# A change to a kernel

A Trainium2 kernel in Tile. Each change is traced through the code before it is run; then its result is given, and at the end why.

## The inputs

From the reference program:

~~~python
D_MODEL = 1024
BATCH = 1
SEQ = 1024
DEPTH = 1
N_BRANCH = 4
BRANCH_W = D_MODEL // 2
RW_N = 64
RW_H = BRANCH_W // RW_N
RW_DECAY_RANK = 64
RW_A_RANK = 64
RW_GN_EPS = 64e-5
RW_SHIFT_W = 3 * BRANCH_W + RW_DECAY_RANK + RW_A_RANK
GLA_H = 4
GLA_DV = BRANCH_W // GLA_H
GLA_DK = GLA_DV // 2
GLA_GATE_RANK = 16
GLA_LOGIT_NORM = 16.0
GLA_CHUNK = 32
ML_H = 4
ML_DV = BRANCH_W // ML_H
ML_DQK = ML_DV // 2
ML_CONV = 4
ML_CHUNK = 64
STAB_INIT = -1e30
HG_H = 4
HG_DK = BRANCH_W // HG_H
HG_DV = BRANCH_W // HG_H
HG_CHUNK = 32
NORM_EPS = 1e-6
COL_SIZES = (
    RW_SHIFT_W, BRANCH_W,
    GLA_H * GLA_DK, GLA_H * GLA_DK, BRANCH_W, GLA_GATE_RANK, BRANCH_W,
    2 * ML_H * ML_DQK, BRANCH_W, ML_H, ML_H, BRANCH_W,
    HG_H * HG_DK, HG_H * HG_DK, BRANCH_W, BRANCH_W,
    N_BRANCH * D_MODEL,
)
N_COLS = sum(COL_SIZES)
kernel_name = 'hybrid_rwkv7_gla_mlstm_hgrn2_gated_merge'
_first_inputs = setup_inputs
_narrow_inputs = setup_inputs
~~~

The reference program's inputs, by name, type and shape:

~~~text
x: float32 [1, 1024, 1024]
c: float32 [1, 1024]
norm_g: float32 [1, 1024]
ada_w: float32 [1, 1024, 3072]
ada_b: float32 [1, 3072]
w_in: float32 [1, 1024, 11416]
rw_mu: float32 [1, 1664]
rw_w0: float32 [1, 512]
rw_w_up: float32 [1, 64, 512]
rw_a0: float32 [1, 512]
rw_a_up: float32 [1, 64, 512]
rw_k_k: float32 [1, 512]
rw_k_a: float32 [1, 512]
rw_r_k: float32 [1, 512]
rw_ln_g: float32 [1, 512]
rw_ln_b: float32 [1, 512]
gla_gk_up: float32 [1, 16, 256]
gla_gk_b: float32 [1, 256]
gla_norm_g: float32 [1, 512]
ml_conv_w: float32 [1, 4, 512]
ml_i_b: float32 [1, 4]
ml_f_b: float32 [1, 4]
ml_norm_g: float32 [1, 512]
hg_lb_logits: float32 [1, 512]
hg_norm_g: float32 [1, 512]
w_branch: float32 [1, 4, 512, 1024]
w_out: float32 [1, 1024, 1024]
final_g: float32 [1024]
~~~

## The kernel

This version passes the check below. Parts that the changes do not touch are left out, as marked.

~~~python
import math
from contextlib import ExitStack
import concourse.bass as bass
import concourse.tile as tile
from concourse import mybir
from concourse._compat import with_exitstack
from concourse.masks import make_identity
F32 = mybir.dt.float32
F32R = mybir.dt.float32r
U32 = mybir.dt.uint32
AF = mybir.ActivationFunctionType
ALU = mybir.AluOpType
AX = mybir.AxisListType
PSUM = bass.MemoryType.PSUM
DRAM = bass.MemoryType.DRAM
P = 128
T = 1024
D = 1024
NH = 2
HT = T // NH
QT = T // 4
KC = D // P
BLK = P * P + P
BW = 512
KAPPA = math.exp(-0.5)
C_RW, C_RWZ = 0, 1664
C_GQ, C_GK, C_GV, C_GC, C_GZ = 2176, 2432, 2688, 3200, 3216
C_MQK, C_MV, C_MI, C_MF, C_MZ = 3728, 4240, 4752, 4756, 4760
C_HQ, C_HF, C_HI, C_HZ = 5272, 5784, 6296, 6808
C_MERGE = 7320
class Hybrid:
    def __init__(self, ctx, tc, ins, out, y_dram):
        self.ctx, self.tc, self.nc = ctx, tc, tc.nc
        self.i, self.out, self.y = ins, out, y_dram
        self.cp = ctx.enter_context(tc.tile_pool(name="const", bufs=1))
        self.wp = ctx.enter_context(tc.tile_pool(name="wts", bufs=2))
        self.ps = ctx.enter_context(tc.tile_pool(name="psum", bufs=1, space=PSUM))
        self.up = ctx.enter_context(tc.tile_pool(name="upool", bufs=1))
        self.n = 0
        self.dr = ctx.enter_context(tc.tile_pool(name="dram", bufs=1, space=DRAM))
    def nm(self, s):
        self.n += 1
        return f"{s}_{self.n}"
    def bank(self, tag, bufs, cols=512):
        return self.ps.tile([P, cols], F32, tag=tag, bufs=bufs, name=self.nm(tag))
    def pj(self):
        return self.bank("pj", 2)
    def iv(self):
        return self.bank("iv", 2)
    def sc(self):
        return self.bank("sc", 2)
    def yw(self):
        return self.bank("yw", 2)
    def h(self, s="h", cols=260):
        return self.wk.tile([P, cols], F32, tag=f"h{cols}", bufs=self.bufs[f"h{cols}"], name=self.nm(s))
    def e(self, s):
        return self.wk.tile([P, HT], F32, tag="e", bufs=self.bufs["e"], name=self.nm(s))
    def hin(self, s, tag="in"):
        return self.wk.tile([P, HT], F32, tag=tag, bufs=self.bufs[tag], name=self.nm(s))
    def pcol(self, name, i=0):
        o = self.prow[name] + i
        return self.PT[:, o : o + 1]
    def consts(self):
        nc, cp = self.nc, self.cp
        self.ident = cp.tile([P, P], F32, name="ident")
        make_identity(nc, self.ident[:])
        i = self.i
        rows = [
            ("c", i["c"], 8), ("norm_g", i["norm_g"], 8), ("ada_b", i["ada_b"], 24),
            ("mu", i["rw_mu"], 13), ("w0", i["rw_w0"], 4), ("a0", i["rw_a0"], 4),
            ("k_k", i["rw_k_k"], 4), ("k_a", i["rw_k_a"], 4), ("r_k", i["rw_r_k"], 4),
            ("ln_g", i["rw_ln_g"], 4), ("ln_b", i["rw_ln_b"], 4), ("gk_b", i["gla_gk_b"], 2),
            ("gla_g", i["gla_norm_g"], 4), ("ml_g", i["ml_norm_g"], 4), ("hg_g", i["hg_norm_g"], 4),
            ("lb", i["hg_lb_logits"], 4), ("conv", i["ml_conv_w"], 16),
        ]
        pr = cp.tile([P, P], F32, name="prow")
        nc.gpsimd.memset(pr[:], 0.0)
        self.prow, o = {}, 0
        for name, ap, n in rows:
            self.prow[name] = o
            if name == "conv":
                src = ap[0].rearrange("k (n p) -> (k n) p", p=P)
            else:
                src = ap.rearrange("a (n p) -> (a n) p", p=P)
            nc.gpsimd.dma_start(pr[o : o + n, :], src)
            o += n
        ps = self.iv()
        nc.tensor.transpose(ps[:, :P], pr[:], self.ident[:])
        self.PT = cp.tile([P, P], F32, name="PT")
        nc.vector.tensor_copy(self.PT[:], ps[:, :P])
        self.bo2 = cp.tile([P, 2], F32, name="bo2")
        nc.gpsimd.memset(self.bo2[:], 0.0)
        nc.gpsimd.memset(self.bo2[0:64, 0:1], 1.0)
        nc.gpsimd.memset(self.bo2[64:128, 1:2], 1.0)
        self.nhalf = cp.tile([P, 8], F32, name="nhalf")
        nc.vector.memset(self.nhalf[:], -0.5)
        PT, pr_ = self.PT, self.prow
        self.DV = cp.tile([P, 72], F32, name="DV")
        self.dv, o = {}, 0
        for name, src, n, s, b in (
            ("omm", "mu", 13, -1.0, 1.0), ("hw0", "w0", 4, 0.5, 0.0), ("ha0", "a0", 4, 0.5, 0.0),
            ("hka", "k_a", 4, 0.5, 0.0), ("omhka", "k_a", 4, -0.5, 1.0), ("hlg", "ln_g", 4, 0.25, 0.0),
            ("hlb", "ln_b", 4, 0.25, 0.0), ("hgla", "gla_g", 4, 0.25, 0.0), ("hml", "ml_g", 4, 0.25, 0.0),
            ("hhg", "hg_g", 4, 0.25, 0.0), ("conv", "conv", 16, 1.0, 0.0),
        ):
            q = pr_[src]
            nc.vector.tensor_scalar(self.DV[:, o : o + n], PT[:, q : q + n], s, b, ALU.mult, ALU.add)
            self.dv[name] = o
            if name == "conv":
                for tap in range(4):
                    v = self.DV[:, o + 4 * tap + 2 : o + 4 * tap + 4]
                    nc.vector.tensor_scalar_mul(v, v, 1.0 / 32)
            o += n
    def dcol(self, name, i=0):
        o = self.dv[name] + i
        return self.DV[:, o : o + 1]
    def make_u(self, first):
        nc, i = self.nc, self.i
        self.uh = [self.up.tile([P, KC, HT], F32R, name=f"uh{h}") for h in range(NH)]
        self.ul = [self.up.tile([P, KC, HT], F32R, name=f"ul{h}") for h in range(NH)]
        self.ada = self.cp.tile([P, 24], F32, name="ada")
        self.cond = self.cp.tile([P, 8], F32, name="cond")
        self.one = self.cp.tile([P, 1], F32, name="one")
        nc.vector.memset(self.one[:], 1.0)
        with self.tc.tile_pool(name="setup", bufs=1) as sp:
            xt = []
            for t in range(8):
                x = sp.tile([P, D], F32, name=f"x{t}")
                nc.sync.dma_start(x[:], i["x"][0, t * P : (t + 1) * P, :])
                xt.append(x)
            self.consts()
            aw = []
            for j in range(KC):
                w = sp.tile([P, KC, 2, P], F32, tag="adaw", bufs=4, name=f"adaw{j}")
                for s in range(2):
                    c0 = s * D + j * P
                    nc.sync.dma_start(w[:, :, s, :], i["ada_w"][0, :, c0 : c0 + P].rearrange("(k p) c -> p k c", p=P))
                aw.append(w)
                if j == 1:
                    ws = [self.wload([(0, self.win(c0))]) for c0 in first]
            ss = sp.tile([P, 8], F32, name="ss")
            rs = sp.tile([P, 8], F32, name="rs")
            xT = [sp.tile([P, HT], F32, name=f"xT{j}") for j in range(2 * KC)]
            for h in range(NH):
                for t in range(4 * h, 4 * h + 4):
                    sq = sp.tile([P, D], F32, tag="sq", bufs=2, name=f"sq{t}")
                    nc.scalar.activation(sq[:], xt[t][:], AF.Square, accum_out=ss[:, t : t + 1])
                    nc.gpsimd.tensor_scalar(rs[:, t : t + 1], ss[:, t : t + 1], 1.0 / D, 1e-6, ALU.mult, ALU.add)
                    nc.gpsimd.tensor_tensor(rs[:, t : t + 1], rs[:, t : t + 1], self.nhalf[:, 0:1], ALU.pow)
                    nc.vector.tensor_scalar_mul(xt[t][:], xt[t][:], rs[:, t : t + 1])
                for k in range(KC):
                    ps = self.iv()
                    for t in range(4):
                        nc.tensor.transpose(ps[:, t * P : (t + 1) * P], xt[4 * h + t][:, k * P : (k + 1) * P], self.ident[:])
                    nc.scalar.copy(xT[2 * k + h][:], ps[:])
            c = self.prow["c"]
            th = sp.tile([P, 8], F32, name="cth")
            hc = sp.tile([P, 8], F32, name="hc")
            nc.scalar.activation(th[:], self.PT[:, c : c + 8], AF.Tanh, scale=0.5)
            nc.vector.tensor_scalar_mul(hc[:], self.PT[:, c : c + 8], 0.5)
            nc.vector.scalar_tensor_tensor(self.cond[:], th[:], 1.0, hc[:], ALU.add, ALU.mult)
            b, g = self.prow["ada_b"], self.prow["norm_g"]
            sD = sp.tile([P, 8], F32, name="sD")
            aps = self.sc()
            pss = [[self.pj() for h in range(NH)], [self.yw() for h in range(NH)]][: len(first)]
            for j in range(KC):
                acc = sp.tile([P, 2, P], F32, tag="adacc", bufs=2, name=f"adacc{j}")
                for k in range(KC):
                    w = aw[j][:, k]
                    if k == 0:
                        nc.vector.tensor_scalar(acc[:], w, self.cond[:, k : k + 1], None, ALU.mult)
                    else:
                        nc.vector.scalar_tensor_tensor(acc[:], w, self.cond[:, k : k + 1], acc[:], ALU.mult, ALU.add)
                for s in range(2):
                    nc.tensor.matmul(aps[:, 8 * s + j : 8 * s + j + 1], lhsT=acc[:, s, :], rhs=self.one[:], start=True, stop=True)
                nc.vector.tensor_tensor(self.ada[:, j : 9 + j : 8], aps[:, j : 9 + j : 8], self.PT[:, b + j : b + 9 + j : 8], ALU.add)
                nc.vector.scalar_tensor_tensor(sD[:, j : j + 1], self.ada[:, 8 + j : 9 + j], 1.0, self.PT[:, g + j : g + j + 1], ALU.add, ALU.mult)
                for h in range(NH):
                    x, u = xT[2 * j + h], sp.tile([P, HT], F32, tag="u", bufs=3, name=f"u{j}{h}")
                    ab = dict(scale=sD[:, j : j + 1], bias=self.ada[:, j : j + 1])
                    nc.scalar.activation(u[:], x[:], AF.Identity, **ab)
                    nc.scalar.copy(self.uh[h][:, j, :], u[:])
                    nc.gpsimd.tensor_tensor(self.ul[h][:, j, :], u[:], self.uh[h][:, j, :].bitcast(F32), ALU.subtract)
                for (hi, lo), pp in zip(ws, pss):
                    for h in range(NH):
                        xh, xl = self.uh[h][:, j, :], self.ul[h][:, j, :]
                        nc.tensor.matmul(pp[h][:], lhsT=hi[:, j, :], rhs=xh, start=j == 0, stop=False)
                        nc.tensor.matmul(pp[h][:], lhsT=lo[:, j, :], rhs=xh, start=False, stop=False)
                        nc.tensor.matmul(pp[h][:], lhsT=hi[:, j, :], rhs=xl, start=False, stop=j == KC - 1)
        return pss
    def gate_col(self, j):
        nc = self.nc
        w = self.wp.tile([P, KC, P], F32, tag="wraw", bufs=1, name=self.nm("gw"))
        c0 = 2 * D + j * P
        nc.sync.dma_start(w[:], self.i["ada_w"][0, :, c0 : c0 + P].rearrange("(k p) c -> p k c", p=P))
        nc.gpsimd.tensor_tensor(w[:], w[:], self.cond[:].unsqueeze(2).broadcast_to([P, KC, P]), ALU.mult)
        a = self.sm.tile([P, P], F32, tag="gacc", bufs=1, name=self.nm("gacc"))
        nc.vector.reduce_sum(a[:], w[:].rearrange("p k c -> p c k"), axis=AX.X)
        ps = self.iv()
        nc.tensor.matmul(ps[:, 0:1], lhsT=a[:], rhs=self.one[:], start=True, stop=True)
        b = self.prow["ada_b"] + 16 + j
        nc.vector.tensor_tensor(self.ada[:, 16 + j : 17 + j], ps[:, 0:1], self.PT[:, b : b + 1], ALU.add)
    def wload(self, pieces, width=P, nk=KC):
        nc = self.nc
        raw = self.wp.tile([P, KC, P], F32, tag="wraw", bufs=1, name=self.nm("wraw"))
        lo = self.wp.tile([P, KC, P], F32R, tag="wlo", bufs=2, name=self.nm("wlo"))
        hi = self.wp.tile([P, KC, P], F32R, tag="whi", bufs=2, name=self.nm("whi"))
        if sum(p[1].shape[1] for p in pieces) < width:
            nc.gpsimd.memset(raw[:, :, :width], 0.0)
        for o, ap in pieces:
            nc.sync.dma_start(raw[:, :nk, o : o + ap.shape[1]], ap.rearrange("(k p) c -> p k c", p=P))
        nc.scalar.copy(hi[:, :nk, :width], raw[:, :nk, :width])
        nc.vector.tensor_tensor(lo[:, :nk, :width], raw[:, :nk, :width], hi[:, :nk, :width].bitcast(F32), ALU.subtract)
        return hi, lo
    def win(self, c0, n=P):
        return self.i["w_in"][0, :, c0 : c0 + n]
    def mm3(self, ps, hi, lo, xh, xl, nk, width=P):
        nc = self.nc
        for k in range(nk):
            a, b = hi[:, k, :width], lo[:, k, :width]
            nc.tensor.matmul(ps[:width, :], lhsT=a, rhs=xh[:, k, :], start=k == 0, stop=False)
            nc.tensor.matmul(ps[:width, :], lhsT=a, rhs=xl[:, k, :], start=False, stop=False)
            nc.tensor.matmul(ps[:width, :], lhsT=b, rhs=xh[:, k, :], start=False, stop=k == nk - 1)
    def project(self, c0, evac, pieces=None, width=P):
        hi, lo = self.wload(pieces or [(0, self.win(c0))], width)
        for h in range(NH):
            ps = self.pj()
            self.mm3(ps, hi, lo, self.uh[h], self.ul[h], KC, width)
            evac(h, ps)
    def silu2(self, src, name, scale=1.0, tag="in"):
        src = src[:, :HT]
        th = self.e("th")
        self.nc.scalar.activation(th[:], src, AF.Tanh, scale=0.5 / scale)
        o = self.hin(name, tag)
        self.nc.vector.scalar_tensor_tensor(o[:], th[:], 1.0, src, ALU.add, ALU.mult)
        return o
    def emit_y(self, m, q, ct, y):
        self.nc.sync.dma_start(self.y[m, q // 2, :, ct, (q % 2) * QT : (q % 2 + 1) * QT], y[:, :QT])
    def a_consts(self):
        nc, cp = self.nc, self.cp
        z = lambda n, shape: cp.tile(shape, F32, name=n)
# ... lines 242 to 250 left out
        for c in range(4):
            for r in range(2):
                for q in range(2):
                    strict = (q == 1) if c % 2 == 0 else (q == 0)
                    v = self.msk[64 * r : 64 * r + 64, c, 64 * q : 64 * q + 64]
                    nc.gpsimd.affine_select(out=v, in_=v, pattern=[[1, 64]], compare_op=ALU.is_ge, fill=0.0,
                                            base=-1 if strict else 0, channel_multiplier=-1)
        self.pmR = {}
        for s in (16, 32):
# ... lines 260 to 270 left out
        self.nd = [self.dr.tile([4, BLK], F32, name=f"nd{b}") for b in range(2)]
        self.xd = [self.dr.tile([8, BLK], F32, name=f"xd{b}") for b in range(2)]
# ... lines 273 to 283 left out
    def pair_mask(self, m, s, right_cols=False):
        nc = self.nc
        nb = 64 // s
        v = m[:].rearrange("p (b t) -> p b t", t=s)
        nc.gpsimd.memset(m[:], 1.0)
        lo = 0 if right_cols else s
        nc.gpsimd.affine_select(out=v, in_=v, pattern=[[-2 * s, nb], [0, s]], compare_op=ALU.is_ge, fill=0.0,
                                base=-lo, channel_multiplier=1)
        nc.gpsimd.affine_select(out=v, in_=v, pattern=[[2 * s, nb], [0, s]], compare_op=ALU.is_ge, fill=0.0,
                                base=lo + s - 1, channel_multiplier=-1)
    def shift_mix(self, ps, col, prev, half, o):
        nc = self.nc
        mu = self.pcol("mu", col)
        nc.scalar.activation(o[:], ps[:], AF.Copy, scale=self.dcol("omm", col))
        if half == 1:
            nc.vector.scalar_tensor_tensor(o[:, 0:1], prev[0][:], mu, o[:, 0:1], ALU.mult, ALU.add)
        else:
            prev[0] = self.sm.tile([P, 1], F32, tag="prev", bufs=6, name=self.nm("prev"))
            nc.vector.tensor_copy(prev[0][:], ps[:, HT - 1 : HT])
        nc.vector.scalar_tensor_tensor(o[:, 1:HT], ps[:, 0 : HT - 1], mu, o[:, 1:HT], ALU.mult, ALU.add)
    def a_code(self):
        nc = self.nc
        self.code, prev = [], [None]
        def ev(h, ps):
            t = self.cp.tile([P, HT], F32, name=f"code{h}")
            self.shift_mix(ps, 12, prev, h, t)
            nc.scalar.activation(t[0:64, :], t[0:64, :], AF.Tanh)
            self.code.append(t)
        for h in range(NH):
            ev(h, self.first[0][h])
    def a_proj(self, p):
        res = self.ast[p] = {}
        for nme, c0, col in (("r", C_RW + p * P, p), ("k", C_RW + 512 + p * P, 4 + p), ("v", C_RW + 1024 + p * P, 8 + p)):
            prev = [None]
            def ev(h, ps, nme=nme, col=col, prev=prev):
                o = res[nme, h] = self.hin(nme)
                self.shift_mix(ps, col, prev, h, o)
            if p == 0 and nme == "r":
                for h in range(NH):
                    ev(h, self.first[1][h])
            else:
                self.project(c0, ev)
    def a_all(self):
        st = self.ast
        items = [(p, q) for p in range(4) for q in range(4)]
        N = len(items)
        self.a_proj(0)
        S = [self.a_front(*items[0])]
        self.a_solve(S[0])
        S.append(self.a_front(*items[1]))
        gi = 0
        for n, (p, q) in enumerate(items):
            self.a_double(S[n])
            gi = self.a_chain(q, S[n], self.Gbd[p % 2], 0 if q == 0 else gi)
            if n + 1 < N:
                self.a_solve(S[n + 1])
            if n + 2 < N:
                S.append(self.a_front(*items[n + 2]))
            if q == 0:
                self.project(C_RWZ + p * P, lambda h, ps: st[p].__setitem__(("z", h), self.silu2(ps, "sz", tag="zz")))
            self.a_out(p, q, S[n], st[p]["z", q // 2])
            S[n] = None
            if q == 1 and p < 3:
                self.a_proj(p + 1)
            self.gates(GA[n])
            self.tails()
    def a_front(self, p, q):
        nc = self.nc
        r, k, v = (self.ast[p][n, q // 2][:, self.qsl(q)] for n in "rkv")
        c4 = lambda t, n=64: t.rearrange("p (c t) -> p c t", t=n)
        S_ = {}
        code = self.code[q // 2][:, (q % 2) * QT : (q % 2 + 1) * QT]
        sq = self.h("sq")
        nc.scalar.activation(sq[:, :QT], k, AF.Square, scale=self.pcol("k_k", p))
        pss = self.iv()
        for t in range(2):
            nc.tensor.matmul(pss[:, 2 * t : 2 * t + 2], lhsT=sq[:, t * P : (t + 1) * P], rhs=self.bo2[:], start=True, stop=True)
        rn = self.sm.tile([P, 4], F32, tag="rn", bufs=3, name=self.nm("rn"))
        nc.vector.tensor_scalar_max(rn[:], pss[:, 0:4], 1e-24)
        nc.gpsimd.tensor_tensor(rn[:], rn[:], self.nhalf[:, 0:4], ALU.pow)
        rb = self.h("rb")
        nc.vector.tensor_copy(c4(rb[:, :QT]), rn[:].unsqueeze(2).broadcast_to([P, 4, 64]))
        pw = self.iv()
        nc.tensor.matmul(pw[:, 0:QT], lhsT=self.wau[0:64, p * P : (p + 1) * P], rhs=code[0:64, :], start=True, stop=True)
        th = self.h("th")
# ... lines 369 to 373 left out
        S = self.h("S")
# ... lines 375 to 382 left out
        fa = self.sm.tile([P, 8], F32, tag="fa", bufs=4, name=self.nm("fa"))
# ... lines 384 to 387 left out
        S_["f"] = fa
        pa = self.iv()
        nc.tensor.matmul(pa[:, 0:QT], lhsT=self.wau[64:128, p * P : (p + 1) * P], rhs=code[64:128, :], start=True, stop=True)
        ta = self.h("ta")
# ... lines 392 to 396 left out
        VW = self.wk.tile([P, 2, 2, P], F32, tag="VW", bufs=self.bufs["VW"], name=self.nm("VW"))
        pv = self.iv()
        for t in range(2):
            nc.tensor.transpose(pv[:, t * P : (t + 1) * P], v[:, t * P : (t + 1) * P], self.ident[:])
        pv4 = pv[:, 0:QT].rearrange("p (c t) -> p c t", t=P)
        nc.scalar.copy(VW[0:64, :, 0, :], pv4[0:64, :, :])
        nc.scalar.copy(VW[64:128, :, 1, :], pv4[64:128, :, :])
        S_["VW"] = VW
        prn = self.iv()
        for t in range(2):
            nc.tensor.transpose(prn[:, t * P : (t + 1) * P], rb[:, t * P : (t + 1) * P], self.ident[:])
        kk = self.h("kk")
        nc.vector.scalar_tensor_tensor(kk[:, :QT], k, self.pcol("k_k", p), prn[:, 0:QT], ALU.mult, ALU.mult)
        AR = self.wk.tile([P, 2, 4, 64], F32, tag="AR", bufs=self.bufs["AR"], name=self.nm("AR"))
        KB = self.wk.tile([P, 2, 4, 64], F32, tag="KB", bufs=self.bufs["KB"], name=self.nm("KB"))
        q4 = lambda a: a.rearrange("p (c q) t -> p c q t", q=2)
        f4 = lambda t: t.rearrange("p (c q t) -> p c q t", q=2, t=64)
        nc.vector.scalar_tensor_tensor(AR[:, :, 1:3, :], f4(kk[:, :QT]), -1.0, q4(c4(E1[:], 65)[:, :, 0:64]), ALU.mult, ALU.mult)
        nc.vector.tensor_tensor(AR[:, :, 0:4:3, :], f4(r), q4(c4(E1[:], 65)[:, :, 1:65]), ALU.mult)
# ... lines 416 to 421 left out
        nc.vector.scalar_tensor_tensor(rk[:, :QT], r, self.pcol("r_k", p), kp[:, :QT], ALU.mult, ALU.mult)
        pb = self.iv()
        nc.tensor.matmul(pb[:, 0:QT], lhsT=self.boh[:], rhs=rk[:, :QT], start=True, stop=True)
        bv = self.wk.tile([P, QT], F32, tag="bv", bufs=self.bufs["bv"], name=self.nm("bv"))
        nc.vector.tensor_tensor(bv[:], v, pb[:, 0:QT], ALU.mult)
        S_["bv"] = bv
        SB = self.wk.tile([P, 4, 2, 192], F32, tag="SB", bufs=self.bufs["SB"], name=self.nm("SB"))
# ... lines 429 to 431 left out
        S_["ARf"] = ARf
        pt = self.iv()
        for j in range(4):
            nc.tensor.transpose(pt[:, j * P : (j + 1) * P], KBf[:, j * P : (j + 1) * P], self.ident[:])
        nc.scalar.copy(SB[:, :, :, 128:192], pt[:].rearrange("p (c h t) -> p c h t", h=2, t=64))
        for h in range(2):
# ... lines 438 to 444 left out
    def a_solve(self, st):
        nc = self.nc
        SB = st["SB"]
        NT, xr = self.NT[self.grp % 2], self.xr[self.grp % 2]
        nd, xd = self.nd[self.grp % 2], self.xd[self.grp % 2]
        XY = self.wk.tile([P, 2, 4, P], F32, tag="XY", bufs=self.bufs["XY"], name=self.nm("XY"))
# ... lines 451 to 454 left out
        nc.scalar.copy(NT4[64:128, :, :, 64:128], SB[64:128, 0:4:2, :, 64:128])
        blk = lambda t, g0, n: bass.AP(tensor=t.tensor, offset=t.offset + g0 * BLK, ap=[[P, P], [BLK, n], [1, P]])
        diag = lambda t, g0: bass.AP(tensor=t.tensor, offset=t.offset + g0 * BLK, ap=[[16 * P + 16, 32], [P, 16], [1, 16]])
        nc.sync.dma_start(blk(nd[:], 0, 4), NT[:])
        nb = self.wk.tile([32, 256], F32, tag="nb", bufs=2, name=self.nm("nb"))
# ... lines 460 to 462 left out
        for i in range(1, 16):
            tm = self.wk.tile([32, 240], F32, tag="tm", bufs=1, name=self.nm("tm"))
# ... lines 465 to 472 left out
    def a_double(self, st):
        nc = self.nc
        SB = st["SB"]
        X, Y, NT = st["X"], st["Y"], st["NT"]
        half = lambda a, s, z: a.rearrange("p (b q t) -> p b q t", q=2, t=s)[:, :, z, :]
        for s in (16, 32):
            pq = self.sc()
            for i in range(4):
                nc.tensor.matmul(pq[:, i * P : (i + 1) * P], lhsT=NT[:, i, :], rhs=X[:, i, :], start=True, stop=True)
            Q = self.wk.tile([P, 4, P], F32, tag="Q", bufs=self.bufs["Q"], name=self.nm("Q"))
# ... lines 483 to 510 left out
    def a_chain(self, q, st, G, gi):
        nc = self.nc
        SB, VW, ARf, fa = st["SB"], st["VW"], st["ARf"], st["f"]
        if q > 0:
# ... lines 515 to 518 left out
            gi += 1
        else:
            nc.gpsimd.memset(G[gi % 2][0:64, 0:64], 0.0)
            nc.gpsimd.memset(G[gi % 2][64:128, 64:128], 0.0)
        for c in range(4):
# ... lines 524 to 527 left out
            gi += 1
            yw = self.yw()
            mm = lambda o, l, r, **kw: nc.tensor.matmul(o, lhsT=l, rhs=r, skip_group_check=True, **kw)
            mm(yw[:, 0:P], ARf[:, c * P : (c + 1) * P], Gc[:], start=True, stop=False)
            Gf = self.sm.tile([P, 64], F32, tag="Gf", bufs=3, name=self.nm("Gf"))
            for h in range(2):
                hr = slice(64 * h, 64 * h + 64)
                nc.gpsimd.tensor_scalar(Gf[hr, :], Gc[hr, hr], fa[hr, c : c + 1], None, ALU.mult)
                mm(yw[ar, hr], SB[kr, c, h, ar], VW[kr, cp_, par, hr], start=False, stop=False)
            nc.vector.tensor_copy(VW[ar, cp_, par, :], yw[ar, 0:P])
            for h in range(2):
                hr = slice(64 * h, 64 * h + 64)
                mm(yw[hr, 128:192], SB[:, c, h, 128:192], VW[:, cp_, par, hr], start=False, stop=True)
            for h in range(2):
                hr = slice(64 * h, 64 * h + 64)
                mm(yw[kr, hr], SB[:, c, h, kr], VW[:, cp_, par, hr], start=False, stop=True)
            for h in range(2):
                hr = slice(64 * h, 64 * h + 64)
                nc.vector.scalar_tensor_tensor(Gn[hr, hr], yw[hr, 128:192], fa[hr, c : c + 1], Gf[hr, :], ALU.mult, ALU.add)
            nc.scalar.copy(VW[kr, cp_, 0, :], yw[kr, 0:P])
        return gi
    def a_out(self, p, q, st, sz):
        nc = self.nc
        y4 = st["VW"][:, :, 0, :].rearrange("p c (h t) -> p c h t", t=64)
        b4 = lambda a: a.rearrange("p (c h) -> p c h", h=2)
        f4 = lambda a: a[:, :QT].rearrange("p (c h t) -> p c h t", h=2, t=64)
        ms = self.sm.tile([P, 8], F32, tag="ms", bufs=3, name=self.nm("ms"))
        nc.vector.reduce_sum(b4(ms[:, 0:4]), y4, axis=AX.X)
        nc.gpsimd.tensor_scalar(ms[:, 0:4], ms[:, 0:4], -1.0 / 64, None, ALU.mult)
        d = self.h("d")
        nc.vector.tensor_tensor(f4(d), y4, b4(ms[:, 0:4]).unsqueeze(3).broadcast_to([P, 2, 2, 64]), ALU.add)
# ... lines 559 to 561 left out
        nc.gpsimd.tensor_scalar(ms[:, 4:8], ms[:, 4:8], 1.0 / 64, 64e-5, ALU.mult, ALU.add)
        nc.gpsimd.tensor_tensor(ms[:, 4:8], ms[:, 4:8], self.nhalf[:, 0:4], ALU.pow)
        nc.vector.tensor_tensor(f4(d), f4(d), b4(ms[:, 4:8]).unsqueeze(3).broadcast_to([P, 2, 2, 64]), ALU.mult)
        def tail():
            pt = self.yw()
            for t in range(2):
                nc.tensor.transpose(pt[:, t * P : (t + 1) * P], d[:, t * P : (t + 1) * P], self.ident[:])
            t1 = self.h("t1")
            nc.vector.scalar_tensor_tensor(t1[:, :QT], pt[:, 0:QT], self.dcol("hlg", p), st["bv"][:], ALU.mult, ALU.add)
            y = self.h("y")
            nc.vector.scalar_tensor_tensor(y[:, :QT], t1[:, :QT], self.dcol("hlb", p), sz[:, self.qsl(q)], ALU.add, ALU.mult)
            self.emit_y(0, q, p, y)
        self.late.append(tail)
    LV = (64, 32, 16, 8, 4, 2, 1)
    def g_consts(self):
        nc, cp = self.nc, self.cp
        self.pmL = {}
        for s in self.LV:
            self.pmL[s] = cp.tile([P, 64], F32, name=f"pmL{s}")
            self.pair_mask(self.pmL[s], s, right_cols=True)
        self.mres = {}
        for n in (32, 64, 128):
            m = cp.tile([P, QT], F32, name=f"mres{n}")
# ... lines 585 to 588 left out
        for b in range(2):
            t = cp.tile([P, 2, P], F32, name=f"AT{b}")
            nc.gpsimd.memset(t[:], 0.0)
            self.AT.append(t)
        self.atn = 0
        lb = self.prow["lb"]
        l = self.PT[:, lb : lb + 4]
        e = cp.tile([P, 4], F32, name="lbe")
        nc.vector.tensor_tensor(e[:], l, l, ALU.subtract)
        nc.scalar.activation(e[:], e[:], AF.Exp)
        r = cp.tile([P, 4], F32, name="lbr")
        nc.vector.reciprocal(r[:], e[:])
        nc.vector.tensor_tensor(e[:], e[:], r[:], ALU.mult)
        self.lb = cp.tile([P, 4], F32, name="lbt")
        nc.vector.tensor_tensor(self.lb[:], e[:], e[:], ALU.subtract)
        self.omlb = cp.tile([P, 4], F32, name="omlb")
        nc.vector.tensor_scalar(self.omlb[:], self.lb[:], -1.0, 1.0, ALU.mult, ALU.add)
    def cums(self, lg):
        out = {}
        for n in (32, 64, 128):
            c = self.h(f"c{n}")
            self.nc.vector.tensor_tensor_scan(c[:, :QT], self.mres[n][:], lg, 0.0, ALU.mult, ALU.add)
            out[n] = c
        return out
    def level_factor(self, s, cs, lg, scale):
        nc = self.nc
        sp = lambda t: t[:, :QT].rearrange("p (b z t) -> p b z t", z=2, t=s)
        x = self.h("lx")
        nb = QT // (2 * s)
        if s == 1:
            nc.scalar.activation(sp(x)[:, :, 1, :], sp(lg)[:, :, 1, :], AF.Exp, scale=scale)
            return x
        c = cs[64] if s == 64 else cs[32]
        ref = sp(c)[:, :, 0, s - 1 : s].broadcast_to([P, nb, s])
        e = self.h("le")
        nc.gpsimd.tensor_tensor(sp(e)[:, :, 0, :], ref, sp(c)[:, :, 0, :], ALU.subtract)
        if s >= 32:
            nc.scalar.activation(sp(x)[:, :, 0, :], sp(e)[:, :, 0, :], AF.Exp, scale=scale)
            nc.scalar.activation(sp(x)[:, :, 1, :], sp(c)[:, :, 1, :], AF.Exp, scale=scale)
        else:
            nc.gpsimd.tensor_tensor(sp(e)[:, :, 1, :], sp(c)[:, :, 1, :], ref, ALU.subtract)
            nc.scalar.activation(x[:, :QT], e[:, :QT], AF.Exp, scale=scale)
        return x
    def rms_out(self, m, q, ct, O, sz, g, eps):
        nc = self.nc
        ss = self.sm.tile([P, 2], F32, tag="ss", bufs=4, name=self.nm("ss"))
        O4 = O[:, :QT].rearrange("p (c t) -> p c t", t=P)
        on = self.h("on")
# ... lines 637 to 639 left out
        nc.gpsimd.tensor_scalar(ss[:], ss[:], 1.0 / P, eps, ALU.mult, ALU.add)
        nc.gpsimd.tensor_tensor(ss[:], ss[:], self.nhalf[:, 0:2], ALU.pow)
        nc.vector.tensor_tensor(on4, O4, ss[:].unsqueeze(2).broadcast_to([P, 2, P]), ALU.mult)
        def tail():
            pt = self.yw()
            for t in range(2):
                nc.tensor.transpose(pt[:, t * P : (t + 1) * P], on[:, t * P : (t + 1) * P], self.ident[:])
            y = self.h("y")
            nc.vector.scalar_tensor_tensor(y[:, :QT], pt[:, 0:QT], g, sz, ALU.mult, ALU.mult)
            self.emit_y(m, q, ct, y)
        self.late.append(tail)
    def tails(self):
        for f in self.late:
            f()
        self.late = []
    def silu_ev(self, name, R):
        return lambda h, ps: R.__setitem__((name, h), self.silu2(ps, name))
    def qcopy(self, name, R):
        def ev(h, ps):
            t = self.hin(name)
            self.nc.scalar.copy(t[:], ps[:])
            R[name, h] = t
        return ev
    @staticmethod
    def qsl(q):
        return slice((q % 2) * QT, (q % 2 + 1) * QT)
    def turn(self, src, name, cols=P, dst=None):
        nc = self.nc
        pv = self.iv()
        for t in range(2):
            nc.tensor.transpose(pv[:, t * P : (t + 1) * P], src[:, t * P : (t + 1) * P], self.ident[:])
        if name is None:
            return pv
        o = self.h(name)
        o4 = o[:, : 2 * cols].rearrange("p (c t) -> p c t", t=cols)
        nc.scalar.copy(o4[:, :, 0:P], pv[:, 0:QT].rearrange("p (c t) -> p c t", t=P))
        return o
    def d_unit(self, hd):
        nc = self.nc
        R = {}
        def ev_f(h, ps):
# ... lines 681 to 692 left out
            nc.scalar.activation(k[:], km[:], AF.Exp, scale=-1.0)
            nc.gpsimd.tensor_scalar(k[:], k[:], self.omlb[:, hd : hd + 1], None, ALU.mult)
            R["lg", h], R["k", h] = lg, k
        def quarter(q):
            if q == 0:
                R["S"] = self.sm.tile([P, P], F32, tag="dS", bufs=4, name=self.nm("dS"))
                nc.gpsimd.memset(R["S"][:], 0.0)
            R["S"] = self.d_quarter(hd, q, *(R[n, q // 2][:, self.qsl(q)] for n in ("q", "k", "lg", "v", "z")), R["S"])
        c = lambda c0, ev: (lambda: self.project(c0 + hd * P, ev))
        return [c(C_HF, ev_f), c(C_HQ, self.silu_ev("q", R)), c(C_HI, self.qcopy("v", R)), c(C_HZ, self.silu_ev("z", R))], quarter
    def d_quarter(self, hd, qi, q, k, lg, v, sz, S):
        nc = self.nc
        cs = self.cums(lg)
        c128 = cs[128]
        ch = lambda t: t[:, :QT].rearrange("p (c t) -> p c t", t=P)
        V = self.turn(v, "V")
        last = ch(c128)[:, :, P - 1 : P]
        f = self.sm.tile([P, 2], F32, tag="df", bufs=4, name=self.nm("df"))
# ... lines 711 to 721 left out
        Z = []
        for s in self.LV:
            x = self.level_factor(s, cs, lg, 1.0)
            sp = lambda t: t[:, :QT].rearrange("p (b z t) -> p b z t", z=2, t=s)
            nc.vector.tensor_tensor(sp(x)[:, :, 1, :], sp(x)[:, :, 1, :], sp(q)[:, :, 1, :], ALU.mult)
            if s > 1:
                nc.vector.tensor_tensor(sp(x)[:, :, 0, :], sp(x)[:, :, 0, :], sp(k)[:, :, 0, :], ALU.mult)
            Z.append(x)
        ps_ = self.iv()
        for c in range(2):
            cs_ = slice(c * P, (c + 1) * P)
            nc.tensor.matmul(ps_[:, cs_], lhsT=kT[:, cs_], rhs=V[:, cs_], start=True, stop=True)
        sc2 = [self.sc() for _ in range(2)]
        for li, s in enumerate(self.LV):
            for c in range(2):
                cc = slice(c * P, (c + 1) * P)
                lhs = (k if s == 1 else Z[li])[:, cc]
                rhs = Z[li][:, cc].rearrange("p (b z t) -> p b z t", z=2, t=s)[:, :, 1, :]
                nc.tensor.matmul(sc2[c][:, 64 * li : 64 * li + 64].rearrange("p (b t) -> p b t", t=s), lhsT=lhs, rhs=rhs,
# ... lines 741 to 743 left out
        AT = self.AT[self.atn % 2]
        self.atn += 1
        dq = self.sm.tile([P, 2], F32, tag="dq", bufs=4, name=self.nm("dq"))
# ... lines 747 to 752 left out
        O = self.h("O")
        for c in range(2):
            cc = slice(c * P, (c + 1) * P)
            po = self.yw()
            nc.tensor.matmul(po[:, 0:P], lhsT=AT[:, c, :], rhs=V[:, cc], start=True, stop=False)
            nc.tensor.matmul(po[:, 0:P], lhsT=qe[:, cc], rhs=S[:], start=False, stop=True)
            nc.vector.scalar_tensor_tensor(O[:, cc], V[:, cc], dq[:, c : c + 1], po[:, 0:P], ALU.mult, ALU.add)
            Sn = self.sm.tile([P, P], F32, tag="dS", bufs=4, name=self.nm("dS"))
            nc.vector.scalar_tensor_tensor(Sn[:], S[:], f[:, c : c + 1], ps_[:, cc], ALU.mult, ALU.add)
            S = Sn
        self.rms_out(3, qi, hd, O, sz, self.dcol("hhg", hd), 4e-6)
        return S
    def misc(self):
        nc, cp = self.nc, self.cp
        self.gup = cp.tile([16, 256], F32, name="gup")
        nc.sync.dma_start(self.gup[:], self.i["gla_gk_up"][0])
        bb = cp.tile([P, 1], F32, name="mlb")
# ... lines 770 to 773 left out
        def ev(h, ps):
            g = cp.tile([16, HT], F32, name=f"gcode{h}")
            nc.scalar.copy(g[:], ps[0:16, :])
            self.gcode.append(g)
            ip, lf = self.hin("ip"), self.hin("lf")
            self.ip.append(ip)
            self.lf.append(lf)
            nc.vector.tensor_scalar(ip[0:4, :HT], ps[32:36, :], bb[32:36, :], None, ALU.add)
            x, e = self.e("fx"), self.e("fe")
            nc.vector.tensor_scalar(x[0:4, :HT], ps[64:68, :], bb[64:68, :], None, ALU.add)
            nc.scalar.activation(e[0:4, :HT], x[0:4, :HT], AF.Abs)
            nc.scalar.activation(e[0:4, :HT], e[0:4, :HT], AF.Exp, scale=-1.0)
# ... lines 786 to 788 left out
    def b_consts(self):
        nc, cp = self.nc, self.cp
        self.Sbd = []
        for b in range(2):
            t = cp.tile([P, 2, P], F32, name=f"Sbd{b}")
            nc.gpsimd.memset(t[:], 0.0)
            self.Sbd.append(t)
    def b_unit(self, pr):
        nc = self.nc
        R = {}
        def quarter(q):
            if q == 0:
                for h in range(2):
                    nc.gpsimd.memset(self.Sbd[0][64 * h : 64 * h + 64, h, :], 0.0)
            g = lambda n: R[n, q // 2][:, self.qsl(q)]
            self.b_quarter(pr, q, g("q"), g("k"), [g("v0"), g("v1")], [g("z0"), g("z1")])
        c = lambda c0, ev: (lambda: self.project(c0, ev))
        return [
            c(C_GQ + pr * P, self.qcopy("q", R)), c(C_GK + pr * P, self.qcopy("k", R)),
            c(C_GV + 2 * pr * P, self.qcopy("v0", R)), c(C_GV + (2 * pr + 1) * P, self.qcopy("v1", R)),
            c(C_GZ + 2 * pr * P, self.silu_ev("z0", R)), c(C_GZ + (2 * pr + 1) * P, self.silu_ev("z1", R)),
        ], quarter
    def b_quarter(self, pr, qi, q, k, v, sz):
        nc = self.nc
        ch = lambda t: t[:, :QT].rearrange("p (c t) -> p c t", t=P)
        SC = 1.0 / 16
# ... lines 815 to 826 left out
        V = [self.turn(v[j], "V") for j in range(2)]
        last = ch(c128)[:, :, P - 1 : P]
        f = self.sm.tile([P, 2], F32, tag="df", bufs=4, name=self.nm("df"))
# ... lines 830 to 846 left out
        Z, R = [], []
        for s in self.LV:
# ... lines 849 to 851 left out
            r = self.wk.tile([P, 2, 2, 64], F32, tag="Zr", bufs=self.bufs["Zr"], name=self.nm("Zr"))
# ... lines 853 to 862 left out
        O = [self.h("O") for _ in range(2)]
        for c in range(2):
# ... lines 865 to 871 left out
            AT = self.AT[self.atn % 2]
# ... lines 873 to 878 left out
            dq = self.sm.tile([P, 2], F32, tag="dq", bufs=4, name=self.nm("dq"))
# ... lines 880 to 892 left out
    def c_consts(self):
        nc, cp = self.nc, self.cp
        W = NH * HT
        self.cm = cp.tile([P, 2, P], F32, name="cmask")
# ... lines 897 to 899 left out
        self.sel = cp.tile([4, 4, P], F32, name="sel")
# ... lines 901 to 903 left out
        self.sel2 = cp.tile([4, 4, 64], F32, name="sel2")
# ... lines 905 to 907 left out
        self.ca = cp.tile([4, W], F32, name="ca")
        self.ct = cp.tile([P, 8, 4, 4], F32, name="ctok")
        self.wc = cp.tile([P, 2, 8], F32, name="cwcb")
        wc = cp.tile([4, 8], F32, name="cwc")
# ... lines 912 to 914 left out
        for h in range(NH):
# ... lines 916 to 926 left out
            mp = self.sm.tile([4, 4], F32, tag="cmp", bufs=2, name=self.nm("cmp"))
# ... lines 928 to 945 left out
        for pr in range(2):
# ... lines 947 to 949 left out
    def c_unit(self, pr):
        nc = self.nc
        R = {}
        def conv_ev(name, ct, scale):
            prev = [None]
            def ev(h, ps):
                acc = self.e("cacc")
                w = lambda tap: self.dcol("conv", 4 * tap + ct)
                nc.scalar.activation(acc[:], ps[:], AF.Copy, scale=w(3))
                for d in (1, 2, 3):
                    nc.vector.scalar_tensor_tensor(acc[:, d:HT], ps[:, 0 : HT - d], w(3 - d), acc[:, d:HT], ALU.mult, ALU.add)
                    if h == 1:
                        nc.vector.scalar_tensor_tensor(acc[:, 0:d], prev[0][:, 3 - d : 3], w(3 - d), acc[:, 0:d], ALU.mult, ALU.add)
                if h == 0:
                    prev[0] = self.sm.tile([P, 3], F32, tag="cprev", bufs=3, name=self.nm("cprev"))
                    nc.vector.tensor_copy(prev[0][:], ps[:, HT - 3 : HT])
                R[name, h] = self.silu2(acc, name, scale)
            return ev
        def quarter(q):
            if q == 0:
                R["C"] = self.sm.tile([P, P + 1], F32, tag="cC", bufs=3, name=self.nm("cC"))
                nc.gpsimd.memset(R["C"][:], 0.0)
            g = lambda n: R[n, q // 2][:, self.qsl(q)]
            R["C"] = self.c_quarter(pr, q, g("q"), g("k"), [g("v0"), g("v1")], [g("z0"), g("z1")], R["C"])
# ... lines 974 to 993 left out
    def c_quarter(self, pr, qi, q, k, v, sz, C):
# ... lines 995 to 999 left out
        V = []
# ... lines 1001 to 1015 left out
        SD = []
# ... lines 1017 to 1027 left out
        for c in range(2):
            pc = self.iv()
            Cn = self.sm.tile([P, N1], F32, tag="cC", bufs=3, name=self.nm("cC"))
            for h in range(2):
# ... lines 1032 to 1036 left out
                t = self.sm.tile([P, N1], F32, tag="ctm", bufs=2, name=self.nm("ctm"))
# ... lines 1038 to 1040 left out
            C = Cn
        for h in range(2):
            st = self.sm.tile([P, 8], F32, tag="cst", bufs=4, name=self.nm("cst"))
# ... lines 1044 to 1056 left out
    def gates(self, n):
        nc = self.nc
        for _ in range(n):
            if not self.gl:
                return
            m, d = self.gl.pop(0)
            def ev(h, ps, m=m, d=d):
                g = self.gp.tile([P, HT], F32, tag="g", bufs=2, name=self.nm("g"))
                nc.scalar.activation(g[:], ps[:], AF.Tanh, scale=0.5)
                nc.scalar.dma_start(self.gdr[m, d, :, h, :], g[:])
            self.project(C_MERGE + D * m + d * P, ev)
    def yload(self, m, h):
        nc = self.nc
        t = self.p2.tile([P, 2, 4, HT], F32R, tag="yt", bufs=2, name=self.nm("yt"))
        for c in range(4):
            r = self.p2.tile([P, HT], F32, tag="yr", bufs=3, name=self.nm("yr"))
            nc.sync.dma_start(r[:], self.y[m, h, :, c, :])
            nc.scalar.copy(t[:, 0, c, :], r[:])
            nc.vector.tensor_tensor(t[:, 1, c, :], r[:], t[:, 0, c, :].bitcast(F32), ALU.subtract)
        return t
    def bload(self, m, d):
        nc = self.nc
        f = lambda t: t[:].rearrange("p k c -> p (k c)").rearrange("p (k c) -> p k c", c=2 * P)
        raw = self.wp.tile([P, KC, P], F32, tag="wraw", bufs=1, name=self.nm("wraw"))
        lo = self.wp.tile([P, KC, P], F32R, tag="wlo", bufs=2, name=self.nm("wlo"))
        hi = self.wp.tile([P, KC, P], F32R, tag="whi", bufs=2, name=self.nm("whi"))
        nc.sync.dma_start(f(raw), self.i["w_branch"][0, m, :, d * P : (d + 2) * P].rearrange("(k p) c -> p k c", p=P))
        nc.scalar.copy(hi[:], raw[:])
        nc.vector.tensor_tensor(lo[:], raw[:], hi[:].bitcast(F32), ALU.subtract)
        return f(hi), f(lo)
    def merge(self, order):
        nc = self.nc
        accum = lambda dt: self.p2.tile([P, NH, HT], dt, tag="acc", bufs=9, name=self.nm("acc"))
# ... lines 1090 to 1095 left out
        for mi, m in enumerate(order):
            if mi:
                y = [self.yload(m, h) for h in range(NH)]
            for d in range(KC):
# ... lines 1100 to 1102 left out
                th = self.p2.tile([P, NH, HT], F32, tag="th", bufs=2, name=self.nm("th"))
                nc.scalar.dma_start(th[:], self.gdr[m, d])
                if mi == 3:
                    mhi.append(accum(F32R))
                    mlo.append(self.p2.tile([P, NH, HT], F32R, name=f"mlo{d}"))
                for h in range(NH):
# ... lines 1109 to 1114 left out
                    g = self.p2.tile([P, HT], F32, tag="g", bufs=2, name=self.nm("g"))
# ... lines 1116 to 1126 left out
    def out_consts(self):
        nc, cp = self.nc, self.cp
        pt = self.iv()
        nc.tensor.transpose(pt[0:8, 0:P], self.ada[:, 16:24], self.ident[:])
        gr = cp.tile([8, P], F32, name="grow")
        nc.vector.tensor_copy(gr[:], pt[0:8, 0:P])
        gd = self.dr.tile([1, D], F32, name="gated")
        nc.sync.dma_start(gd[:].rearrange("a (k p) -> (a k) p", p=P), gr[:])
        self.gd = gd
    def wout_piece(self, n, j):
        nc = self.nc
        if j == 0:
            self.wo.append([self.up.tile([P, KC, HT], F32R, tag=f"{t}{n}", name=f"{t}o{n}") for t in ("uh", "ul")])
            self.gate = self.p2.tile([P, HT], F32, tag="gate", name=self.nm("gate"))
# ... lines 1141 to 1144 left out
        for k in range(2):
            r = self.p2.tile([P, HT], F32, tag="yr", bufs=3, name=self.nm("yr"))
# ... lines 1147 to 1152 left out
    def finish(self, mh, ml):
        nc, i, p2, wo = self.nc, self.i, self.p2, self.wo
        rows = [p2.tile([P, 4, D], F32, tag="yt", bufs=2, name=f"rows{j}") for j in range(2)]
        fg = rows[0][:, 1, :]
        nc.scalar.dma_start(fg, i["final_g"].unsqueeze(0).broadcast_to([P, D]))
        for t in range(8):
# ... lines 1159 to 1161 left out
            ss = p2.tile([P, 2], F32, tag="fss", bufs=2, name=self.nm("fss"))
# ... lines 1163 to 1181 left out
def hybrid_trunk_kernel(ctx, tc, x, c, norm_g, ada_w, ada_b, w_in, rw_mu, rw_w0, rw_w_up, rw_a0, rw_a_up, rw_k_k, rw_k_a,
# ... lines 1183 to 1187 left out
    ydr = k.dr.tile([4, NH, P, 4, HT], F32, name="ydram")
    k.y = ydr
    k.gdr = k.dr.tile([4, KC, P, NH, HT], F32, name="gdram")
# ... lines 1191 to 1193 left out
    cp = k.cp
    for units, consts, bufs in PARTS:
        with ExitStack() as c1:
            k.cp = c1.enter_context(tc.tile_pool(name="const1", bufs=1))
            k.wk = c1.enter_context(tc.tile_pool(name="wk", bufs=1))
            k.sm = c1.enter_context(tc.tile_pool(name="sm", bufs=2))
# ... lines 1200 to 1203 left out
    k.cp = cp
    k.p2 = ctx.enter_context(tc.tile_pool(name="p2", bufs=1))
    k.gp = k.p2
    k.finish(*k.merge((0, 1, 2, 3)))
GA = (1, 1, 1, 1) * 4
GB = ((0, 1, 0, 1),) * 4 + ((0, 0, 0, 1),) * 3 + ((1, 1, 1, 1),)
WO = ((0, 4), (0, 6), (1, 0), (1, 2), (1, 4), (1, 6), (2, 0), (2, 2))
PARTS = (
# ... lines 1212 to 1216 left out
_INS = ["x", "c", "norm_g", "ada_w", "ada_b", "w_in", "rw_mu", "rw_w0", "rw_w_up", "rw_a0", "rw_a_up", "rw_k_k", "rw_k_a",
        "rw_r_k", "rw_ln_g", "rw_ln_b", "gla_gk_up", "gla_gk_b", "gla_norm_g", "ml_conv_w", "ml_i_b", "ml_f_b", "ml_norm_g",
        "hg_lb_logits", "hg_norm_g", "w_branch", "w_out", "final_g"]
_OUTS = [((1, 1024, 1024), "float32")]
def kernel(**inputs):
# ... lines 1222 to 1228 left out
    for name in _INS:
        a = _np.ascontiguousarray(inputs[name])
        arrays[f"in_{name}_dram"] = a
        args.append(nc.dram_tensor(f"in_{name}_dram", a.shape, _mybir.dt.from_np(a.dtype), kind="ExternalInput").ap())
    for i, (shape, dtype) in enumerate(_OUTS):
        dt = _mybir.dt.from_np(_np.dtype(dtype))
        args.append(nc.dram_tensor(f"out_{i}_dram", shape, dt, kind="ExternalOutput").ap())
# ... lines 1236 to 1240 left out
~~~

## The check

Each version is built for the chip and then run in the instruction-level simulator with its race detector on. The run must end, and the outputs must be finite and agree with the reference within bounds. A version can fail by a data race, a semaphore race, a deadlock, NaN or inf, wrong values, a read of memory that it has not written, or a refusal by the build. The simulator fills memory that was never written with NaN and refuses most reads of bytes that still belong to an earlier tile. Tile gives a tile its slot at its first write; tiles of one tag take their slots in the order in which the code first writes them, while other ready work may be reordered; a deadlock over slots is found when the kernel is built.

## Change 1, to the kernel above

~~~diff
--- before.py
+++ after.py
@@ -60,7 +60,7 @@
     def pcol(self, name, i=0):
         o = self.prow[name] + i
         return self.PT[:, o : o + 1]
-    def consts(self):
+    def consts(self, sp):
         nc, cp = self.nc, self.cp
         self.ident = cp.tile([P, P], F32, name="ident")
         make_identity(nc, self.ident[:])
@@ -73,27 +73,37 @@
             ("gla_g", i["gla_norm_g"], 4), ("ml_g", i["ml_norm_g"], 4), ("hg_g", i["hg_norm_g"], 4),
             ("lb", i["hg_lb_logits"], 4), ("conv", i["ml_conv_w"], 16),
         ]
-        pr = cp.tile([P, P], F32, name="prow")
-        nc.gpsimd.memset(pr[:], 0.0)
-        self.prow, o = {}, 0
+        self.PT = cp.tile([P, P], F32, name="PT")
+        self.prow, o, self.loads = {}, 0, []
+        pr = None
         for name, ap, n in rows:
+            if name in ("c", "mu"):
+                o0, pr = o, sp.tile([P, P], F32, name=f"prow{o}")
             self.prow[name] = o
             if name == "conv":
                 src = ap[0].rearrange("k (n p) -> (k n) p", p=P)
             else:
                 src = ap.rearrange("a (n p) -> (a n) p", p=P)
-            nc.gpsimd.dma_start(pr[o : o + n, :], src)
+            load = lambda d=pr[o - o0 : o - o0 + n, :], src=src: nc.scalar.dma_start(d, src)
+            load() if o0 == 0 else self.loads.append(load)
             o += n
-        ps = self.iv()
-        nc.tensor.transpose(ps[:, :P], pr[:], self.ident[:])
-        self.PT = cp.tile([P, P], F32, name="PT")
-        nc.vector.tensor_copy(self.PT[:], ps[:, :P])
+            if name == "ada_b":
+                self.pturn(pr, 0, o)
+        self.prest = (pr, o0, o)
+        self.nhalf = cp.tile([P, 8], F32, name="nhalf")
+        nc.vector.memset(self.nhalf[:], -0.5)
+    def pturn(self, pr, o0, o1):
+        n = o1 - o0
+        ps = self.bank("yw", 2)
+        self.nc.tensor.transpose(ps[:, :n], pr[:n, :], self.ident[:n, :n])
+        self.nc.vector.tensor_copy(self.PT[:, o0:o1], ps[:, :n])
+    def consts2(self):
+        nc, cp = self.nc, self.cp
+        self.pturn(*self.prest)
         self.bo2 = cp.tile([P, 2], F32, name="bo2")
         nc.gpsimd.memset(self.bo2[:], 0.0)
         nc.gpsimd.memset(self.bo2[0:64, 0:1], 1.0)
         nc.gpsimd.memset(self.bo2[64:128, 1:2], 1.0)
-        self.nhalf = cp.tile([P, 8], F32, name="nhalf")
-        nc.vector.memset(self.nhalf[:], -0.5)
         PT, pr_ = self.PT, self.prow
         self.DV = cp.tile([P, 72], F32, name="DV")
         self.dv, o = {}, 0
@@ -123,12 +133,12 @@
         self.one = self.cp.tile([P, 1], F32, name="one")
         nc.vector.memset(self.one[:], 1.0)
         with self.tc.tile_pool(name="setup", bufs=1) as sp:
+            self.consts(sp)
             xt = []
             for t in range(8):
                 x = sp.tile([P, D], F32, name=f"x{t}")
                 nc.sync.dma_start(x[:], i["x"][0, t * P : (t + 1) * P, :])
                 xt.append(x)
-            self.consts()
             aw = []
             for j in range(KC):
                 w = sp.tile([P, KC, 2, P], F32, tag="adaw", bufs=4, name=f"adaw{j}")
@@ -153,6 +163,8 @@
                     for t in range(4):
                         nc.tensor.transpose(ps[:, t * P : (t + 1) * P], xt[4 * h + t][:, k * P : (k + 1) * P], self.ident[:])
                     nc.scalar.copy(xT[2 * k + h][:], ps[:])
+                    if self.loads:
+                        self.loads.pop(0)()
             c = self.prow["c"]
             th = sp.tile([P, 8], F32, name="cth")
             hc = sp.tile([P, 8], F32, name="hc")
@@ -181,6 +193,8 @@
                     nc.scalar.activation(u[:], x[:], AF.Identity, **ab)
                     nc.scalar.copy(self.uh[h][:, j, :], u[:])
                     nc.gpsimd.tensor_tensor(self.ul[h][:, j, :], u[:], self.uh[h][:, j, :].bitcast(F32), ALU.subtract)
+                if j == 2:
+                    self.consts2()
                 for (hi, lo), pp in zip(ws, pss):
                     for h in range(NH):
                         xh, xl = self.uh[h][:, j, :], self.ul[h][:, j, :]
~~~

### Trace

1. The diff, hunk by hunk.
- `consts(self, sp)`: takes the setup pool.
- Rows: the single 128-row `prow` tile in `cp` and its memset go. Two tiles from `sp` replace it, opened at "c" and at "mu". The DMAs move from `nc.gpsimd` to `nc.scalar`, and those of the second tile are kept as lambdas in `self.loads`.
- `PT` is filled in two parts by the new `pturn`, which uses PSUM tag `yw` with 2 bufs where `self.iv()` was used. `nhalf` moves up.
- `consts2`: second `pturn`, then `bo2` and `DV`.
- `make_u`: `consts(sp)` moves before the x loads. One deferred load is issued per `k` in the transpose loop. `consts2()` is called at `j == 2`, before that trip's matmuls.

2. Row counts. c 0–7, norm_g 8–15, ada_b 16–39, so at "ada_b" `o` is 40 and `self.pturn(pr, 0, o)` turns 40 rows. "mu" sets `o0 = 40`, and mu fills tile rows 0–12. The rest follow: w0 at 53, a0 57, k_k 61, k_a 65, r_k 69, ln_g 73, ln_b 77, gk_b 81, gla_g 83, ml_g 87, hg_g 91, lb 95, conv 99–114. `prest` is (pr, 40, 115), 75 rows, each with its own DMA. No unwritten row enters the transpose, because `pr[:n, :]` stops at 75. The missing memset therefore exposes nothing.

3. Are all deferred loads issued? 17 entries less 3 immediate ones leave 14. The loop runs 2 × 8 = 16 trips and pops one each while the list is non-empty: trip 0 issues mu, trip 6 issues ln_b, trip 13 issues conv. The defaults `d=...` and `src=src` bind at definition, so late binding does not redirect them. All come before `j == 2`.

4. Operands of `pturn`. The transpose takes a [n, 128] input, an [n, n] identity and a [128, n] output: n = 40 and n = 75, both under 128, fp32 in and out, starting at partition 0. The output takes 160 or 300 bytes of one 2 KiB bank. The copy out is VectorE, PSUM to SBUF, 4-byte. The DMAs are plain fp32 copies on the ACT queue, which the Trainium skill's DMA page allows as HWDGE. Legal.

5. Early reads of `PT` and `nhalf`. `make_u` reads `PT` at c (0–7), norm_g (8–15) and ada_b (from 16), all filled by the first `pturn`. `nhalf` is written in `consts`, before the `ALU.pow` calls that read it. `DV` and `bo2` have no printed reader inside `make_u`; `dcol` is called by the units afterwards. These close on names and order of writes.

6. How many tiles of tag `yw` are live around `j == 2`? The tag has 2 slots. In order of first write:
- #1: the first `pturn`, written by a transpose and read by the `tensor_copy` into `PT[:, 0:40]`. It frees at once.
- #2 and #3: from `pss = [[self.pj() ...], [self.yw() ...]][: len(first)]`. Their first write is the matmul with `start=j == 0`.
- #4: the second `pturn`, called from `consts2()` at `j == 2`.

The slice could drop the `yw` pair if `first` had one entry. The call in `hybrid_trunk_kernel` is left out. However, `a_code` reads `self.first[0][h]` and `a_proj`, for p = 0 and "r", reads `self.first[1][h]` as PSUM results for `shift_mix`. The `pss` list has precisely that shape, so two entries are needed.

7. Slots by hand. #1 takes slot 0. At j = 0, #2 takes slot 1 and #3 takes slot 0 once #1 is released (or the reverse). Both accumulate: j = 0 starts, j = 1 adds, and the stop comes at j = 7. Their last readers are not in `make_u` at all but in `a_proj(0)`, through `shift_mix`. At j = 2, `ps = self.bank("yw", 2)` asks for a slot and its transpose is the first write. Both slots are occupied by #2 and #3.

8. Can #2 or #3 be released without #4? A release depends on all accessors of the tile. The readers include `nc.scalar.activation(o[:], ps[:], AF.Copy, scale=self.dcol("omm", col))` and `scalar_tensor_tensor(..., mu, ...)`, with `mu = self.pcol("mu", col)`. `dcol("omm", 0)` is a column of `DV`, written in `consts2` from `PT[:, 40:53]`. Those columns are written only by `tensor_copy(self.PT[:, o0:o1], ps[:, :n])` of the second `pturn`, which reads #4. `pcol("mu")` is in the same columns.

The chain is: transpose into #4 waits for the release of #2 or #3. That release waits for `shift_mix` on `first[1]`. `shift_mix` waits for `DV` and `PT`, and these wait for the copy out of #4. It is a cycle.

9. Could reordering open it? Tiles of one tag take their slots in code order, so #4 comes after #2 and #3. Running the j = 3 to 7 matmuls ahead does not help, since the evacuation still needs `DV`. The old code did not meet this: its only transpose of the rows used `iv` and was issued before `pss` was written. The `pj` pair of `first[0]` is stuck likewise, because `a_code` also uses `omm`, but the `yw` pair is what holds #4 out.

10. Remaining places. `sp.tile` for the rows needs 512 bytes per partition per tile against the 512 freed from `cp`, small growth. The setup pool closes only after `consts2` in code order, so the second row tile is still open at its transpose. Nothing else there fails.

11. Forecast. Data ordering, row coverage and operand rules close. The fault is the slot cycle on tag `yw`: the second parameter transpose waits for two accumulators whose evacuation needs that transpose's result. It holds on every schedule and should be met while the kernel is built, before any value is computed.

Verdict before the run: it deadlocks (chance of passing: 3 in 100).

### Result

The version deadlocked.

~~~text
DeadlockException: Deadlock detected!
Tile yw_29_416 (needed by I-417, InstMatmult from kernel.py::98) is waiting for a slot of tag 'yw' of pool 'psum' (bufs=2); all of that tag's slots are held by yw_27_327, yw_28_328.
Tile pj_37_720 (needed by I-721, InstMatmult from kernel.py::235) is waiting for a slot of tag 'pj' of pool 'psum' (bufs=2); all of that tag's slots are held by pj_25_325, pj_26_326.
Tile wraw_201_1380 (needed by I-1383, InstDMACopy from kernel.py::225) is waiting for a slot of tag 'wraw' of pool 'wts' (bufs=1); all of that tag's slots are held by wraw_189_1305.
Tile whi_191_1307 (needed by I-1309, InstTensorCopy from kernel.py::226) is waiting for a slot of tag 'whi' of pool 'wts' (bufs=2); all of that tag's slots are held by whi_36_716, whi_44_781.
If the tiles on a line above must be live at the same time, raise bufs= for their tag or give some of them another tag.
  line 1250, in kernel: with _tile.TileContext(nc) as tc:
~~~

## Trying a fix

Steps 6 to 8 found this fault: yw_29_416 is the second `pturn` tile, and yw_27_327 and yw_28_328, holding both yw slots, are the accumulators. The pj, wraw and whi lines queue behind it. Tag sc fits: only `aps` holds one of its two slots.

~~~diff
--- before.py
+++ after.py
@@ -95,5 +95,5 @@
     def pturn(self, pr, o0, o1):
         n = o1 - o0
-        ps = self.bank("yw", 2)
+        ps = self.sc()
         self.nc.tensor.transpose(ps[:, :n], pr[:n, :], self.ident[:n, :n])
         self.nc.vector.tensor_copy(self.PT[:, o0:o1], ps[:, :n])
~~~

Tag sc is first written by the first `pturn`, then by `aps`, then by the second `pturn`. The first tile is released by its copy into `PT`, so the third finds a free slot while `aps` stays live. The tag still has two banks, so PSUM does not grow. What remains is a hidden second fault, such as the SBUF total with two row tiles in the setup pool; the increase is small, so passing is likely. Chance of passing: 92 in 100.

The patched version passed the check.

The run confirms that a tag with a free slot at `j == 2` lets the build finish and the outputs agree; it shows nothing of the SBUF total beyond that it fits, and the patched version was not run on a chip. The patch cures the cycle and keeps the deferred loads and the split. It only gives up the spare `sc` slot for two short transposes. `self.iv()` in the same line would also break the cycle, since the copies that empty the earlier `iv` tiles in `make_u` wait for nothing from the second `pturn`.

## Why change 1 failed

The rule is that a tile keeps its slot until its last accessor, so a step on which that accessor depends cannot wait for a slot of a tag whose slots are all held by such tiles. This is how Tile releases slots; the two slots of `yw` are in the code. The original kernel finished `PT` and `DV` in `consts()`, with `iv`, before `pss` was written.

On a chip. The build stops while the instructions are being ordered, so no program exists and nothing reaches a chip.

The trace in hindsight. Steps 6 to 9 decided it and hold. Step 6 inferred two entries in `first` because the call is left out; the two held `yw` tiles confirm it. The patched version differs in the one `ps` line, so the deferred loads, the row split and the operands cleared in steps 2 to 5 passed in the simulator. Step 3 names one trip wrongly: with mu at trip 0, trip 6 issues ln_g and trip 7 issues ln_b; its count of 14 loads stands. Step 2's "each with its own DMA" is true of the 14 entries, not of the 75 rows. Step 1 places `consts2()` before that trip's matmuls; that holds for those into `pss`, while the two into `aps` come earlier in the trip. None of these slips touches the verdict.

To carry over. When a setup step is moved between the first write and the last read of long-lived tiles, such as PSUM accumulators, count the slots of the tag it borrows, and check whether the last reads of the tiles that hold them need that step's result.
